# Attention-phase schedule: placement of the interleaved projection pieces, an early small-weight split, and the order of compressed-weight and output work on ACT and DVE

A Trainium2 kernel in raw Bass, reviewed for correctness before it was run.

## The reference

~~~python
import numpy as np
import jax
import jax.numpy as jnp
from jax import lax
D_MODEL = 1024
BATCH = 1
SEQ = 512
DEPTH = 2
EPS = 1e-6
ROPE_THETA = 10000.0
NEG = -1e30
TINY = 1e-30
Q_BLOCK = 128
NSA_HEADS = 8
NSA_KV_GROUPS = 2
NSA_HEAD_DIM = 64
CMP_BLOCK = 32
CMP_STRIDE = 16
CMP_HIDDEN = 4 * NSA_HEAD_DIM
SLC_BLOCK = 64
SLC_TOPK = 16
N_LOCAL_FORCED = 2
FORCE_BONUS = 1e4
SLC_Q_BLOCK = 64
WINDOW = 512
MLA_HEADS = 8
MLA_Q_LORA = 256
MLA_KV_LORA = 128
MLA_NOPE = 64
MLA_ROPE = 32
MLA_V = 64
D_FF = 4 * D_MODEL
NSA_Q_COLS = NSA_HEADS * NSA_HEAD_DIM
NSA_KV_COLS = 2 * NSA_KV_GROUPS * NSA_HEAD_DIM
NSA_GATE_COLS = 3 * NSA_HEADS
IN_SPLITS = (NSA_Q_COLS, NSA_KV_COLS, NSA_KV_COLS, NSA_KV_COLS, NSA_GATE_COLS,
             MLA_Q_LORA, MLA_KV_LORA, MLA_ROPE, D_MODEL, D_MODEL)
IN_COLS = sum(IN_SPLITS)
kernel_name = 'hybrid_nsa_mla_gated_block'
def rms_norm(x, g):
    xf = x.astype(jnp.float32)
    y = xf * lax.rsqrt(jnp.mean(xf * xf, axis=-1, keepdims=True) + EPS)
    return (y * g.astype(jnp.float32)).astype(x.dtype)
def rope(x, pos):
    d = x.shape[-1]
    inv = ROPE_THETA ** (-jnp.arange(0, d, 2, dtype=jnp.float32) / d)
    ang = pos.astype(jnp.float32)[:, None] * inv[None, :]
    cos, sin = jnp.cos(ang), jnp.sin(ang)
    x1, x2 = jnp.split(x.astype(jnp.float32), 2, axis=-1)
    out = jnp.concatenate([x1 * cos - x2 * sin, x1 * sin + x2 * cos], axis=-1)
    return out.astype(x.dtype)
def masked_softmax(s, mask):
    sf = jnp.where(mask, s.astype(jnp.float32), NEG)
    m = jnp.max(sf, axis=-1, keepdims=True)
    e = jnp.where(mask, jnp.exp(sf - m), 0.0)
    p = e / jnp.maximum(jnp.sum(e, axis=-1, keepdims=True), TINY)
    return p.astype(s.dtype)
def split_cols(t):
    offsets = np.cumsum(np.array(IN_SPLITS))[:-1].tolist()
    return jnp.split(t, offsets, axis=-1)
def overlap_matrix(n_cmp, n_slc):
    start = np.arange(n_cmp) * CMP_STRIDE
    sel = np.arange(n_slc) * SLC_BLOCK
    lo = np.maximum(start[:, None], sel[None, :])
    hi = np.minimum(start[:, None] + CMP_BLOCK, sel[None, :] + SLC_BLOCK)
    return (np.clip(hi - lo, 0, None) / CMP_BLOCK).astype(np.float32)
_gather_bg = jax.vmap(jax.vmap(lambda t, i: t[i]))
def nsa_attention(q_flat, kv_cmp, kv_slc, kv_win, gate_logits, cmp_pe, cmp_w1, cmp_w2, pos):
    B, S, _ = q_flat.shape
    G, R, hd = NSA_KV_GROUPS, NSA_HEADS // NSA_KV_GROUPS, NSA_HEAD_DIM
    scale = hd ** -0.5
    q = rope(q_flat.reshape(B, S, G, R, hd).transpose(0, 2, 3, 1, 4), pos)
    def split_kv(kv):
        a = kv.reshape(B, S, 2, G, hd).transpose(2, 0, 3, 1, 4)
        return rope(a[0], pos), a[1]
    k_c, v_c = split_kv(kv_cmp)
    k_s, v_s = split_kv(kv_slc)
    k_w, v_w = split_kv(kv_win)
    n_cmp = (S - CMP_BLOCK) // CMP_STRIDE + 1
    blk_idx = jnp.arange(n_cmp)[:, None] * CMP_STRIDE + jnp.arange(CMP_BLOCK)[None, :]
    def compress(t, j):
        tb = t[:, :, blk_idx] + cmp_pe[j]
        h = jax.nn.silu(tb.reshape(B, G, n_cmp, CMP_BLOCK * hd) @ cmp_w1[j])
        return h @ cmp_w2[j]
    kc = compress(k_c, 0)
    vc = compress(v_c, 1)
    cmp_end = jnp.arange(n_cmp) * CMP_STRIDE + CMP_BLOCK - 1
    cmp_mask = cmp_end[None, :] <= pos[:, None]
    s_cmp = jnp.einsum('bgrsd,bgnd->bgrsn', q, kc) * scale
    p_cmp = masked_softmax(s_cmp, cmp_mask)
    o_cmp = jnp.einsum('bgrsn,bgnd->bgrsd', p_cmp, vc)
    n_slc = S // SLC_BLOCK
    k_top = min(SLC_TOPK, n_slc)
    ov = jnp.asarray(overlap_matrix(n_cmp, n_slc))
    imp = jnp.einsum('bgrsn,nj->bgsj', p_cmp.astype(jnp.float32), ov)
    blk = jnp.arange(n_slc)[None, :]
    cur = (pos // SLC_BLOCK)[:, None]
    causal = blk <= cur
    forced = (blk == 0) | ((cur - blk >= 0) & (cur - blk < N_LOCAL_FORCED))
    score = jnp.where(causal, imp + jnp.where(forced, FORCE_BONUS, 0.0), NEG)
    vals, sel_idx = lax.top_k(score, k_top)
    sel_ok = vals > 0.5 * NEG
    QS = SLC_Q_BLOCK
    nq = S // QS
    qc = jnp.moveaxis(q.reshape(B, G, R, nq, QS, hd), 3, 0)
    ic = jnp.moveaxis(sel_idx.reshape(B, G, nq, QS, k_top), 2, 0)
    okc = jnp.moveaxis(sel_ok.reshape(B, G, nq, QS, k_top), 2, 0)
    pc = pos.reshape(nq, QS)
    def slc_block(args):
        qb, ib, okb, tb = args
        tok = (ib[..., None] * SLC_BLOCK + jnp.arange(SLC_BLOCK)).reshape(
            ib.shape[:-1] + (ib.shape[-1] * SLC_BLOCK,))
        kg = _gather_bg(k_s, tok)
        vg = _gather_bg(v_s, tok)
        mask = jnp.repeat(okb, SLC_BLOCK, axis=-1) & (tok <= tb[:, None])
        s = jnp.einsum('bgrqd,bgqtd->bgrqt', qb, kg) * scale
        p = masked_softmax(s, mask[:, :, None])
        return jnp.einsum('bgrqt,bgqtd->bgrqd', p, vg)
    o_slc = lax.map(slc_block, (qc, ic, okc, pc))
    o_slc = jnp.moveaxis(o_slc, 0, 3).reshape(B, G, R, S, hd)
    nb = S // Q_BLOCK
    pad = ((0, 0), (0, 0), (WINDOW, 0), (0, 0))
    band = jnp.arange(nb)[:, None] * Q_BLOCK + jnp.arange(Q_BLOCK + WINDOW)[None, :]
    kband = jnp.moveaxis(jnp.pad(k_w, pad)[:, :, band], 2, 0)
    vband = jnp.moveaxis(jnp.pad(v_w, pad)[:, :, band], 2, 0)
    kpos = band - WINDOW
    qw = jnp.moveaxis(q.reshape(B, G, R, nb, Q_BLOCK, hd), 3, 0)
    pw = pos.reshape(nb, Q_BLOCK)
    def win_block(args):
        qb, kb, vb, tq, tk = args
        diff = tq[:, None] - tk[None, :]
        mask = (tk[None, :] >= 0) & (diff >= 0) & (diff < WINDOW)
        s = jnp.einsum('bgrqd,bgkd->bgrqk', qb, kb) * scale
        p = masked_softmax(s, mask)
        return jnp.einsum('bgrqk,bgkd->bgrqd', p, vb)
    o_win = lax.map(win_block, (qw, kband, vband, pw, kpos))
    o_win = jnp.moveaxis(o_win, 0, 3).reshape(B, G, R, S, hd)
    g = jax.nn.sigmoid(gate_logits).reshape(B, S, 3, G, R).transpose(2, 0, 3, 4, 1)[..., None]
    o = g[0] * o_cmp + g[1] * o_slc + g[2] * o_win
    return o.transpose(0, 3, 1, 2, 4).reshape(B, S, NSA_HEADS * hd)
def mla_attention(cq, ckv, k_rope_raw, q_norm, kv_norm, w_uq, w_ukv, pos):
    B, S, _ = cq.shape
    H = MLA_HEADS
    dq = MLA_NOPE + MLA_ROPE
    q = (rms_norm(cq, q_norm) @ w_uq).reshape(B, S, H, dq).transpose(0, 2, 1, 3)
    q = jnp.concatenate([q[..., :MLA_NOPE], rope(q[..., MLA_NOPE:], pos)], axis=-1)
    kv = (rms_norm(ckv, kv_norm) @ w_ukv).reshape(B, S, H, MLA_NOPE + MLA_V).transpose(0, 2, 1, 3)
    k_nope, v = kv[..., :MLA_NOPE], kv[..., MLA_NOPE:]
    k_pe = rope(k_rope_raw[:, None], pos)
    k = jnp.concatenate([k_nope, jnp.broadcast_to(k_pe, (B, H, S, MLA_ROPE))], axis=-1)
    scale = dq ** -0.5
    nb = S // Q_BLOCK
    qc = jnp.moveaxis(q.reshape(B, H, nb, Q_BLOCK, dq), 2, 0)
    pc = pos.reshape(nb, Q_BLOCK)
    def blk(args):
        qb, tq = args
        s = jnp.einsum('bhqd,bhkd->bhqk', qb, k) * scale
        p = masked_softmax(s, tq[:, None] >= pos[None, :])
        return jnp.einsum('bhqk,bhkd->bhqd', p, v)
    o = jnp.moveaxis(lax.map(blk, (qc, pc)), 0, 2).reshape(B, H, S, MLA_V)
    return o.transpose(0, 2, 1, 3).reshape(B, S, H * MLA_V)
def setup_inputs(seed: int = 0) -> dict:
    key = jax.random.key(seed)
    ks = jax.random.split(key, 20)
    L = DEPTH
    hd = NSA_HEAD_DIM
    def nrm(k, shape, scale):
        return jax.random.normal(k, shape, jnp.float32) * scale
    def gain(k, shape):
        return 1.0 + nrm(k, shape, 0.02)
    return {
        'x': nrm(ks[0], (BATCH, SEQ, D_MODEL), 1.0),
        'attn_norm': gain(ks[1], (L, D_MODEL)),
        'w_in': nrm(ks[2], (L, D_MODEL, IN_COLS), D_MODEL ** -0.5),
        'cmp_pe': nrm(ks[3], (L, 2, CMP_BLOCK, hd), 0.1),
        'cmp_w1': nrm(ks[4], (L, 2, CMP_BLOCK * hd, CMP_HIDDEN), (CMP_BLOCK * hd) ** -0.5),
        'cmp_w2': nrm(ks[5], (L, 2, CMP_HIDDEN, hd), CMP_HIDDEN ** -0.5),
        'nsa_w_o': nrm(ks[6], (L, NSA_Q_COLS, D_MODEL), NSA_Q_COLS ** -0.5),
        'mla_q_norm': gain(ks[7], (L, MLA_Q_LORA)),
        'mla_kv_norm': gain(ks[8], (L, MLA_KV_LORA)),
        'mla_w_uq': nrm(ks[9], (L, MLA_Q_LORA, MLA_HEADS * (MLA_NOPE + MLA_ROPE)), MLA_Q_LORA ** -0.5),
        'mla_w_ukv': nrm(ks[10], (L, MLA_KV_LORA, MLA_HEADS * (MLA_NOPE + MLA_V)), MLA_KV_LORA ** -0.5),
        'mla_w_o': nrm(ks[11], (L, MLA_HEADS * MLA_V, D_MODEL), (MLA_HEADS * MLA_V) ** -0.5),
        'w_out': nrm(ks[12], (L, D_MODEL, D_MODEL), D_MODEL ** -0.5),
        'mlp_norm': gain(ks[13], (L, D_MODEL)),
        'w_up': nrm(ks[14], (L, D_MODEL, D_FF), D_MODEL ** -0.5),
        'w_down': nrm(ks[15], (L, D_FF, D_MODEL), D_FF ** -0.5),
        'final_norm': gain(ks[16], (D_MODEL,)),
    }
def reference(x, attn_norm, w_in, cmp_pe, cmp_w1, cmp_w2, nsa_w_o, mla_q_norm, mla_kv_norm,
              mla_w_uq, mla_w_ukv, mla_w_o, w_out, mlp_norm, w_up, w_down, final_norm):
    S = x.shape[1]
    pos = jnp.arange(S, dtype=jnp.int32)
    for l in range(DEPTH):
        xn = rms_norm(x, attn_norm[l])
        (nsa_q, kv_c, kv_s, kv_w, nsa_g, cq, ckv, k_rope_raw,
         gate_a, gate_b) = split_cols(xn @ w_in[l])
        o_a = nsa_attention(nsa_q, kv_c, kv_s, kv_w, nsa_g, cmp_pe[l], cmp_w1[l], cmp_w2[l], pos)
        o_b = mla_attention(cq, ckv, k_rope_raw, mla_q_norm[l], mla_kv_norm[l],
                            mla_w_uq[l], mla_w_ukv[l], pos)
        merged = (jax.nn.sigmoid(gate_a) * (o_a @ nsa_w_o[l])
                  + jax.nn.sigmoid(gate_b) * (o_b @ mla_w_o[l]))
        x = x + merged @ w_out[l]
        hn = rms_norm(x, mlp_norm[l])
        x = x + jnp.square(jax.nn.relu(hn @ w_up[l])) @ w_down[l]
    return rms_norm(x, final_norm)
_drawn_inputs = setup_inputs
def setup_inputs(seed=0):
    import zlib
    import numpy as np
    out = dict(_drawn_inputs(seed))
    spreads = {}
    factors = {'attn_norm': 8.0,
     'cmp_pe': 2.711,
     'mla_q_norm': 8.0,
     'mla_kv_norm': 8.0,
     'final_norm': 2.846}
    for name, (base, spread) in spreads.items():
        noise = np.random.default_rng([zlib.crc32(name.encode()), seed]).standard_normal(out[name].shape)
        drawn = base * np.exp(spread * noise) if base else spread * noise
        out[name] = jnp.asarray(drawn.astype(out[name].dtype))
    for name, factor in factors.items():
        out[name] = (out[name] * factor).astype(out[name].dtype)
    return out
~~~

## The kernel before

This version passed the check below.

Parts that the change does not touch are left out, as marked.

~~~python
from contextlib import ExitStack
import concourse.bass as bass
from concourse import mybir
F32 = mybir.dt.float32
R32 = mybir.dt.float32r
BF16 = mybir.dt.bfloat16
ACT = mybir.ActivationFunctionType
ALU = mybir.AluOpType
AX = mybir.AxisListType
P = 128
L = 2
S = 512
D = 1024
KT = D // P
QT = S // P
HD = 64
HEADS = 8
PAIRS = HEADS // 2
N_CMP = (S - 32) // 16 + 1
NC = 32
EPS = 1e-6
TINY = 1e-30
NSA_SCALE = HD ** -0.5
MLA_SCALE = 96 ** -0.5
NGATE = 2 * KT
PREFIX = [("KC", 0), ("VC", 0), ("KS", 0), ("V", 0), ("KW", 0), ("V", 1), ("Q", 0), ("CQ", 0), ("Q", 1), ("CQ", 1),
          ("W1", 0), ("CQ", 2), ("W1", 1), ("Q", 2), ("W1", 2), ("MISC", 0), ("W1", 3), ("Q", 3), ("W1", 4), ("GATE", 0),
          ("GATE", 1), ("W1", 5), ("W2K", 0), ("GATE", 2), ("W1", 6), ("GATE", 3), ("W1", 7), ("GATE", 4), ("W2V", 0)]
FIRST_GATE, EARLY = 5, 12
DURING = [("GATE", i) for i in range(FIRST_GATE, EARLY)] + [("MLA", 0)] + [("GATE", i) for i in range(EARLY, NGATE)]
LATE = [("MLA", 1), ("MLA", 2), ("WA", 0), ("MLA", 3), ("WA", 1), ("WA", 2), ("WA", 3)]
UNITS = PREFIX + DURING + LATE
UNIT = {item: u for u, item in enumerate(UNITS)}
U_WB = len(UNITS)
U_OUT = U_WB + KT // 2
U_MLP = U_OUT + KT
QUARTERS = 4
U_QUARTER = 2 * KT
NU = U_MLP + QUARTERS * U_QUARTER
SMALL_UNITS = ("W1", "W2K", "W2V")
SMALL = [u for u, item in enumerate(UNITS) if item[0] in SMALL_UNITS]
BIG = [u for u in range(NU) if u not in SMALL]
SN = {u: n for n, u in enumerate(SMALL)}
BN = {u: b for b, u in enumerate(BIG)}
NS, NB = len(SMALL), len(BIG)
BN.update({NU + b: NB + b for b in range(2)})
SMALL_AT = {("Q", 1): [0], ("CQ", 1): [1], ("CQ", 2): [2], ("Q", 2): [3], ("MISC", 0): [4], ("Q", 3): [5],
            ("GATE", 1): [7], ("GATE", 2): [8], ("GATE", 3): [9]}
def earlier(u):
    if u in SN:
        return SMALL[SN[u] - 2] if SN[u] >= 2 else -1
    return BIG[BN[u] - 2] if BN[u] >= 2 else BN[u] - 2
WUSED0 = 2
NSA_JOBS = [(t, e, br, qt) for t in range(PAIRS) for e in range(2) for br in range(2) for qt in reversed(range(QT))]
MLA_JOBS = [(t, e, 0, qt) for t in range(PAIRS) for e in range(2) for qt in reversed(range(QT))]
JOBS = NSA_JOBS + MLA_JOBS
NJ, NSA_NJ = len(JOBS), len(NSA_JOBS)
NHP = NJ // QT
NHEAD = 2 * HEADS
PT_STEP = 384
PT_LEN = 3 * PT_STEP + S
LAG_SUM, LAG_T, LAG_SPLIT, LAG_PV, LAG_O = 2, 4, 5, 6, 7
STEPS = NJ + LAG_O + 2
LATE_AT = {STEPS - 5: [0, 2], STEPS - 4: [1, 3], STEPS - 3: [4, 5]}
LATE_ROW = {m: j + 1 for m, j in ((2, NJ - 5), (3, NJ - 4), (4, NJ - 3), (5, NJ - 1))}
PROB_ROWS = [0, 1, 2, 3, 6]
PIECES = 4
FILL = {i: [] for i in range(STEPS)}
FILL[10].append((("WT", 0), 0))
FILL[12].append((("WT", 1), 0))
for n in range(len(DURING) * PIECES):
    at = max(n - 1, 0) if n < PIECES else n - 1 + n // PIECES if n < 3 * PIECES else 14 + (n - 3 * PIECES) * 6 // 5
    FILL[at].append((DURING[n // PIECES], n % PIECES))
for item, steps in ((("MLA", 1), (65, 66, 67, 71)), (("MLA", 2), (73, 74, 75, 78)), (("WA", 0), (76, 77, 79, 80)),
                    (("MLA", 3), (81, 82, 83, 86)), (("WA", 1), (84, 85, 87, 88)), (("WA", 2), (90, 91, 93, 94)),
                    (("WA", 3), (96, 97, 98, 99))):
    for piece, i in enumerate(steps):
        FILL[i].append((item, piece))
FIRST_STEP = {item: min(i for i in FILL if (item, 0) in FILL[i]) for item in DURING + LATE}
LAST_STEP = {item: max(i for i in FILL if any(item == x for x, _ in FILL[i])) for item in DURING + LATE}
SPLIT_STEP = {}
for u in range(UNIT[DURING[0]] + 1, U_WB + 2):
    SPLIT_STEP[u] = max(FIRST_STEP[UNITS[u - 1]] if u <= U_WB else 0,
                        max([LAST_STEP.get(UNITS[v], -1) + 1 for v in BIG if v < min(u, U_WB) and (u - v) % 2 == 0], default=0))
def tile_of(item, piece):
    name, i = item
    if name == "MLA":
        return [("MQ", i, 0), ("MQ", i, 1), ("MK", i, 0), ("MV", i, 0)][piece]
    if name == "WA":
        return ("A", 2 * i + piece // 2)
    return item
def ends(item, piece):
    return not (item[0] == "GATE" and piece < PIECES - 1 or item[0] == "WA" and piece % 2 == 0)
FIRST_TILES = [("KC", 0), ("VC", 0), ("KS", 0), ("KW", 0), ("Q", 0), ("CQ", 0), ("Q", 1), ("CQ", 1), ("CQ", 2), ("Q", 2),
               ("CM", 0), ("MISC", 0), ("CB", 0), ("CB", 1), ("GT", 0), ("Q", 3), ("HT", 0), ("GATE", 0), ("GATE", 1),
               ("W2K", 0), ("GATE", 2), ("CS", 0), ("GATE", 3), ("CS", 1), ("GATE", 4), ("HT", 1), ("W2V", 0)]
ENDED = [(i, tile_of(*piece)) for i in range(STEPS) for piece in FILL[i] if ends(*piece)]
TILES = FIRST_TILES + [t for _, t in ENDED]
TILE = {t: g for g, t in enumerate(TILES)}
G_OUT = len(TILES)
G_MLP = G_OUT + KT
NG = G_MLP + QUARTERS * U_QUARTER
GFREE0 = KT + 4
EMPTY = {}
for i, t in ENDED:
    EMPTY[t] = max([i + 1] + list(EMPTY.values()))
EMPTY_AT = {i: [t for t in EMPTY if EMPTY[t] == i] for i in range(-2, STEPS + 1)}
BANK = {t: g % 4 for g, t in enumerate(FIRST_TILES)}
for t in (("HT", 1), ("W2V", 0), ("WT", 0), ("WT", 1)):
    BANK[t] = 5
shared = [t for _, t in ENDED if t[0] != "WT"]
for n, t in enumerate(shared):
    BANK[t] = (n + 1 + BANK["GATE", FIRST_GATE - 1]) % 2
LAST_BANKS = [0, 1, 4, 5]
BANKS = [BANK[t] for t in TILES] + [LAST_BANKS[n % 4] for n in range(NG - G_OUT)]
BEFORE = [max([h for h in range(g) if BANKS[h] == BANKS[g]],
              default=max([-len(LAST_BANKS)] + [h - NG for h in range(NG) if BANKS[h] == BANKS[g]])) for g in range(NG)]
LAST_T = [max(g for g, t in enumerate(FIRST_TILES) if BANK[t] == 2 + i) for i in range(2)]
ROPED = [("KC", 0), ("KS", 0), ("KW", 0), ("Q", 0), ("Q", 1), ("Q", 2), ("Q", 3)]
PR_ATTN, PR_MLP, PR_QN, PR_KVN, PR_PE, NPAR = 0, 8, 16, 18, 19, 51
QK_AFTER = [NSA_NJ // 2, NSA_NJ, NSA_NJ + 8, NSA_NJ + 16]
V_AFTER = [8, NSA_NJ // QT, NSA_NJ // QT + 2, NSA_NJ // QT + 4]
MHI, MLO = {}, {}
for i in range(STEPS):
    for t in EMPTY_AT[i] + EMPTY_AT[i - 1]:
        if (t[0] in ("MK", "MV")) == (t in EMPTY_AT[i]) and t[0] in ("MQ", "MK", "MV"):
            MHI[t] = len(MHI)
    for name, p in DURING + LATE:
        if name == "MLA" and p < 2:
            if FIRST_STEP[name, p] == i:
                MHI["PE", p] = len(MHI)
            if FIRST_STEP[name, p] == i - 1:
                MLO["PE", p] = len(MLO)
    for t in EMPTY_AT[i - 2]:
        if t[0] == "MQ":
            MLO[t] = len(MLO)
NMHI, NMLO = len(MHI), len(MLO)
AREA = 10240
# ... lines 139 to 149 left out
def build(nc, units, units_n, params, x_in, tables, cf32, cmasks, gates_dram, out):
    ctx = ExitStack()
    with ctx:
        def sb(name, shape, dt):
            return ctx.enter_context(nc.sbuf_tensor(name, shape, dt))
        def bank(name):
            return ctx.enter_context(nc.psum_tensor(name, [P, 512], F32))
        def sem(name):
            return ctx.enter_context(nc.semaphore(name))
# ... lines 159 to 164 left out
        with nc.sbuf_tensor("csq", [P, 3, S], F32) as csq:
            pass
        pcT = sb("pcT", [P, 2, 2, S], R32)
        with nc.sbuf_tensor("narrow", [P, 2, 2, 1024], R32) as narrow:
            with nc.sbuf_tensor("stage_n", [P, 2, 1024], F32) as stage_n:
                pass
        cn = sb("cn", [P, 2, 3, S], R32)
        on = sb("on", [P, 2, 3, S], R32)
        vblk = sb("vblk", [P, 2, 4, P], R32)
        F = sb("F", [P, 8, S], F32)
        E = sb("E", [P, 6, S], F32)
        Y = sb("Y", [P, 2, S], F32)
# ... lines 177 to 192 left out
        QS = area[:, 0:4096].rearrange("p (h n) -> p h n", h=HEADS)
        KN = area[:, 4096:8192].rearrange("p (g b c n) -> p b g c n", b=2, g=2, c=2)
        VN = area[:, 8192:10240].rearrange("p (t b g n) -> p t b g n", t=QT, b=2, g=2)
        MQ = area[:, 0:4096].rearrange("p (s e c n) -> p s e c n", s=2, e=2, c=2)
        MK = area[:, 4096:8192].rearrange("p (s e c n) -> p s e c n", s=2, e=2, c=2)
        MV = [pcT[:, 0, :, :].rearrange("p c n -> p (c n)").rearrange("p (t e n) -> p t e n", t=QT, e=2),
              area[:, 8192:9216].rearrange("p (t e n) -> p t e n", t=QT, e=2)]
        H = area[:, 0:8192].rearrange("p (c m n) -> p c m n", c=2, m=KT)
        PT = area_b[:, :].rearrange("p (s c n) -> p s c n", s=2, c=2)
        TB = area_b[:, 0:4096].rearrange("p (k j c n) -> p k j c n", k=2, j=16, c=2)
        HK = area_b[:, 4096:4352].rearrange("p (c j n) -> p c j n", c=2, j=2)
        kcmp = area_b[:, S + PT_STEP:S + PT_STEP + 4 * NC].rearrange("p (c n) -> p c n", c=2)
        HV = area_b[:, 4352:5376].rearrange("p (c j g n) -> p c j g n", c=2, j=2, g=2)
# ... lines 206 to 210 left out
        G = [bank("G0"), bank("G1")]
        SB = [bank("S0"), bank("S1")]
        TP = [bank("T0"), bank("T1")]
        O = [bank("O0"), bank("O1")]
        PS = G + TP + O
# ... lines 216 to 253 left out
        def tp_view(i, qt):
            return TP[i][:, 0:(qt + 1) * P].rearrange("p (k n) -> p k n", n=P)
        def closes(j):
            t, e, br, qt = JOBS[j]
            if qt > 0 or (j < NSA_NJ and br == 0):
                return None
            return (0 if j < NSA_NJ else HEADS) + 2 * t + e
        def o_place(n, c):
# ... lines 262 to 348 left out
        def _(pool):
# ... lines 350 to 356 left out
            with pool.Fori(0, L) as l:
# ... lines 358 to 387 left out
                def mla_key_rest(p, scaled):
                    pool.wait_ge(s_scl, l * NJ + scaled)
                    u = max(v for v in SPLIT_STEP if SPLIT_STEP[v] <= FIRST_STEP["MLA", p])
                    split_done(pool, l, u)
                    pool.wait_ge(s_mhi, l * NMHI + (MHI["PE", p] + 1))
# ... lines 393 to 422 left out
                for i in range(STEPS):
                    for u in SPLIT_STEP:
                        if SPLIT_STEP[u] == i - 1:
                            split_lo(u)
                    if i % 2 == 0 and 0 <= i - LAG_SUM < NJ:
                        scale(i - LAG_SUM)
                        scale(i - LAG_SUM + 1)
                    j = i - LAG_O - 2
                    if 0 <= j < NJ - 1 and closes(j) is not None:
                        done = [u for u in SPLIT_STEP if SPLIT_STEP[u] < i]
                        if done:
                            split_done(pool, l, max(done))
                        output_rest(closes(j), min((i - LAG_SUM) // 2 * 2 + 2, NJ))
                    for p in range(2):
                        if FIRST_STEP["MLA", p] == i - 1:
                            mla_key_rest(p, (i - LAG_SUM) // 2 * 2 + 2)
                    for m in range(KT):
                        if EMPTY["A", m] == i + 4:
                            load_gate(m)
                    for t in EMPTY_AT[i - 2]:
                        if t[0] == "GATE":
                            store_gate(t[1])
# ... lines 445 to 460 left out
        def _(act):
# ... lines 462 to 485 left out
            with act.Fori(0, L) as l:
# ... lines 487 to 540 left out
                def c_square(c):
                    emptied(("CQ", c))
                    act.activation(csq[:, c, :], E[:, c, :], ACT.Square).then_inc(s_csq, 1)
                def c_root():
# ... lines 545 to 580 left out
                def compressed_exp(i):
                    act.wait_ge(s_kpe, l + 1)
                    act.wait_ge(s_cmax, l * 2 + (i + 1))
                    act.activation(E[:, 3 + i, :], F[:, 4 + i, :], ACT.Exp).then_inc(s_cexp, 1)
                def compressed_hi(gr):
                    act.wait_ge(s_cT, l * 2 + (gr + 1))
                    act.activation(pcT[:, gr, 0, :], g_tile(("WT", gr))[:, :], ACT.Copy).then_inc(s_cThi, 1)
                def probs_hi(j):
                    hp, qt = j // QT, JOBS[j][3]
# ... lines 590 to 633 left out
                for u, item in enumerate(PREFIX):
                    name, i = item
                    if u in BN and item != ("GATE", FIRST_GATE - 1):
                        split_hi(l, BIG[BN[u] + 2])
                    if u == 0:
# ... lines 639 to 648 left out
                    if item == ("V", 1):
                        v_hi()
                        k_hi(1)
                    if item == ("CQ", 0):
                        q_hi(0)
                    if item == ("CQ", 1):
                        q_hi(1)
                    if name == "CQ":
                        c_square(i)
                    if item == ("Q", 2):
                        c_root()
                    if name == "MISC":
                        q_hi(2)
                        swap_key()
                    if item == ("Q", 3):
                        nsa_gates()
                        hidden_copy(0)
                        hidden_tanh(0)
                    if item in ROPED:
                        swap(ROPED.index(item))
                    if item == ("GATE", 0):
                        hidden_hi(0)
                        split_hi(l, UNIT["W2K", 0])
                        q_hi(3)
                    if item == ("GATE", 2):
                        kc_hi()
                    if item == ("W1", 7):
                        hidden_copy(1)
                        hidden_tanh(1)
                    if name == "GATE":
                        gate_tanh(i)
                    for n in SMALL_AT.get(item, []):
                        split_hi(l, SMALL[n])
                act.wait_ge(s_cspread, l * 2 + 2)
                for i in range(STEPS):
                    if 0 <= i - LAG_SPLIT < NJ:
                        probs_hi(i - LAG_SPLIT)
                    for t in EMPTY_AT[i]:
                        if t[0] == "MK":
                            mla_k(t[1])
                        if t[0] == "MV":
                            mla_v(t[1])
                    if i < NJ:
                        exps(i)
                    if i == 0:
                        hidden_hi(1)
                    if i in (2, 4):
                        compressed_exp(i // 4)
                    if i == 3:
                        vc_hi()
                    for t in EMPTY_AT[i]:
                        if t[0] == "WT":
                            compressed_hi(t[1])
                    for t in EMPTY_AT[i - 1]:
                        if t[0] == "GATE":
                            gate_tanh(t[1])
                        if t[0] == "MQ":
                            mla_q(t[1], t[2])
                    j = i - LAG_O
                    if 0 <= j < NJ and closes(j) is not None:
                        output_hi(j, closes(j))
                    for u in SPLIT_STEP:
                        if SPLIT_STEP[u] == i:
                            split_hi(l, u)
                    for p in range(PAIRS):
                        if FIRST_STEP["MLA", p] == i:
                            mla_begin(p)
                    if 10 <= i < 13:
                        c_hi(i - 10)
                for m in range(KT):
                    if m % 2 == 0:
                        split_hi(l, U_WB + m // 2 + 2)
                    act.wait_ge(s_mg, l * KT + (m + 1))
                    act.activation(H[:, 0, m, :], F[:, 6 + m % 2, :], ACT.Copy).then_inc(s_mghi, 1)
                for m in range(KT):
                    split_hi(l, U_OUT + m + 2)
                    square(l * 2 + 1, m, l * NG + (G_OUT + m + 1 + GFREE0), par[:, PR_MLP + m:PR_MLP + m + 1])
                def up(f):
                    for m in range(KT):
                        if isinstance(f, int) and m == 0:
                            root(l * 2 + 1)
                        split_hi(l, U_MLP + m + 2, f)
                        if isinstance(f, int) and m == 0:
                            spread(l * 2 + 1)
                        act.wait_ge(s_gfree, l * NG + f * U_QUARTER + (G_MLP + m + 1 + GFREE0))
                        act.activation(H[:, 0, m, :], Y[:, m % 2, :], ACT.Square).then_inc(s_hhi, 1)
                up(0)
                with act.Fori(0, QUARTERS - 1) as f:
                    for m in range(KT):
                        split_hi(l, U_MLP + KT + m + 2, f)
                    up(f + 1)
                for m in range(KT):
# ... lines 741 to 745 left out
        def _(dve):
# ... lines 747 to 779 left out
            with dve.Fori(0, L) as l:
# ... lines 781 to 832 left out
                def key_products():
                    own(("MISC", 0))
                    dve.tensor_tensor(kpe[64:128, :], E[64:128, 5, :], tabM[64:128, :], ALU.mult).then_inc(s_pe1, 1)
                def key_sum():
# ... lines 837 to 894 left out
                def compressed_max(i):
                    dve.wait_ge(s_cs, l * 2 + (i + 1))
                    sc = g_tile(("CS", i))[:, :].rearrange("p (a n) -> p a n", n=NC)
                    chain.mark(dve.tensor_reduce(small[:, i, 0:16], sc, AX.X, ALU.max, negate=True))
                    chain.wait()
                    dve.wait_ge(s_kl, l * 2 + 2)
# ... lines 901 to 905 left out
                def compressed_weights(i, part):
# ... lines 907 to 913 left out
                    elif part == 1:
                        chain.wait()
                        chain.mark(dve.tensor_reduce(tot, e3, AX.X, ALU.add))
                        chain.wait()
                        chain.mark(dve.tensor_scalar(tot, tot, TINY, None, ALU.max))
                        chain.wait()
                        chain.mark(dve.reciprocal(tot, tot))
# ... lines 921 to 928 left out
                def compressed_lo(gr):
                    dve.wait_ge(s_cThi, l * 2 + (gr + 1))
                    dve.tensor_tensor(pcT[:, gr, 1, :], g_tile(("WT", gr))[:, :], pcT[:, gr, 0, :], ALU.subtract)\
                        .then_inc(s_gfree, 1)
                def max_of(i):
                    w = (JOBS[i][3] + 1) * P
                    dve.wait_ge(s_scores, l * NJ + (i + 1))
                    dve.tensor_reduce(nmx[:, i % 4:i % 4 + 1], SB[i % 2][:, 0:w], AX.X, ALU.max, negate=True)\
                        .then_inc(s_max, 1)
                def sums_of(j):
                    dve.wait_ge(s_exp, l * NJ + (j + 2))
                    dve.reciprocal(rsum[:, j % 8:j % 8 + 2], sums[:, j % 4:j % 4 + 2]).then_inc(s_rsum, 1)
                def probs_lo(j):
                    slot, qt = (j // QT) % 2, JOBS[j][3]
                    dve.wait_ge(s_phi, l * NJ + (j + 1))
                    dve.tensor_tensor(pt_view(slot, 1, qt), tp_view(j % 2, qt), pt_view(slot, 0, qt), ALU.subtract)\
                        .then_inc(s_plo, 1)
                def output_lo(n):
                    half_ = slice(64 * (n % 2), 64 * (n % 2) + 64)
                    dve.wait_ge(s_ohi, l * NHEAD + (n + 1))
# ... lines 949 to 992 left out
                dve.tensor_copy(par[:, 0:PR_QN], par_all[:, bass.ds(l * NPAR, PR_QN)])
                dve.tensor_scalar(par[:, PR_QN:PR_KVN], par_all[:, bass.ds(l * NPAR + PR_QN, 2)], MLA_SCALE, None, ALU.mult)
                dve.tensor_copy(par[:, PR_KVN:NPAR], par_all[:, bass.ds(l * NPAR + PR_KVN, NPAR - PR_KVN)]).then_inc(s_par, 1)
                dve.wait_ge(s_par, l + 1)
                norm_diagonals(l * 2)
                for u, item in enumerate(PREFIX):
# ... lines 999 to 1006 left out
                    if name == "VC":
                        evac(item, item, E[:, 0, :])
                    if name == "CQ":
                        if i == 0:
                            dve.wait_ge(s_cc, l * 2 + 2)
                        if i == 1:
                            dve.wait_ge(s_tb, l * 2 + 2)
                        evac(item, item, E[:, i, :])
                    if name == "MISC":
                        evac(item, item, E[:, 5, :])
                        key_products()
# ... lines 1018 to 1021 left out
                    if name == "GATE":
                        if i >= 2:
                            dve.wait_ge(s_gst[i % 2], l * (16 * KT) + 16 * (i // 2))
                        evac(item, item, Y[:, i % 2, :])
                    if 0 < u and u in BN and item != ("GATE", FIRST_GATE - 1):
                        split_lo(l, BIG[BN[u] + 2])
                    if name == "VC":
# ... lines 1029 to 1032 left out
                        blocks(1)
                    if name == "KW":
                        blocks_lo(1)
                    if item == ("V", 1):
                        v_lo()
                    if item == ("CQ", 0):
                        q_lo(0)
                    if item == ("CQ", 1):
                        q_lo(1)
                    if item == ("W1", 2):
                        c_diagonals()
                    if name == "MISC":
                        q_lo(2)
                        key_sum()
                        for c in range(3):
                            c_norm(c)
                    if item == ("Q", 3):
                        nsa_gates()
                        hidden_sum(0)
                        hidden(0)
                    if item in ROPED:
                        rotated(ROPED.index(item))
                    if item == ("GATE", 0):
                        split_lo(l, UNIT["W2K", 0])
                        q_lo(3)
                    if item == ("W1", 7):
                        hidden_sum(1)
                        hidden(1)
                    if item in (("GATE", 3), ("GATE", 4)):
                        compressed_max(i - 3)
                    for n in SMALL_AT.get(item, []):
                        split_lo(l, SMALL[n])
                for i in range(STEPS):
                    if i < NJ:
                        max_of(i)
                    if i % 2 == 0 and 0 <= i - LAG_SUM < NJ:
                        sums_of(i - LAG_SUM)
                    if 0 <= i - LAG_SPLIT < NJ:
                        probs_lo(i - LAG_SPLIT)
                    j = i - LAG_O - 1
                    if 0 <= j < NJ and closes(j) is not None:
                        output_lo(closes(j))
                    if i == 0:
                        hidden_lo(1)
                    if i == 3:
                        vc_lo()
                    for t in EMPTY_AT[i]:
                        name = t[0]
                        if name == "WT":
                            compressed_lo(t[1])
                        if name == "GATE":
                            dve.wait_ge(s_gst[t[1] % 2], l * (16 * KT) + 16 * (t[1] // 2))
                            evac(t, t, Y[:, t[1] % 2, :])
                        if name == "MQ":
                            mla_rotate(t[1], t[2])
                        if name == "MK":
                            mla_k(t[1])
                        if name == "MV":
                            mla_v(t[1])
                        if name == "A":
                            gated_half(t[1])
                    if 4 <= i < 10:
                        compressed_weights((i - 4) // 3, (i - 4) % 3)
                    if 11 <= i < 14:
                        c_lo(i - 11)
                for m in range(KT):
                    if m % 2 == 0:
                        dve.wait_ge(s_first, l * 8 + (4 + m // 2 + 1))
                    else:
                        dve.wait_ge(s_wused, l * NU + (U_WB + m // 2 + 1 + WUSED0))
                    late_gate_here(dve, l, m)
                    dve.scalar_tensor_tensor(F[:, 4 + m % 2, :], late_gate[m % 6], 1.0, b_tile(m)[:, :], ALU.add, ALU.mult)\
                        .then_inc(s_mab, 1)
                    if m > 0:
                        merged_lo(m - 1)
                    if m == KT - 2:
                        split_lo(l, U_OUT + 1)
                    dve.wait_ge(s_mab, l * KT + (m + 1))
                    own(("A", m))
                    dve.tensor_tensor(F[:, 6 + m % 2, :], F[:, 4 + m % 2, :], half_out[m], ALU.add).then_inc(s_mg, 1)
                merged_lo(KT - 1)
                for m in range(KT):
                    dve.wait_ge(s_wused, l * NU + (U_OUT + m + 1 + WUSED0))
                    dve.scalar_tensor_tensor(x[:, m, :], last_tile(m)[:, :], 0.5, x[:, m, :], ALU.mult, ALU.add)\
                        .then_inc(s_gfree, 1)
                    split_lo(l, U_OUT + m + 2)
                    norm_sum(l * 2 + 1, m, par[:, PR_MLP + m:PR_MLP + m + 1])
                def up(f):
                    for m in range(KT):
                        if isinstance(f, int) and m == 0:
                            norm_diagonals(l * 2 + 1)
                            split_lo(l, U_MLP + m + 2, f)
                            dve.wait_ge(s_rs, l * 2 + 2)
                        dve.wait_ge(s_wused, l * NU + f * U_QUARTER + (U_MLP + m + 1 + WUSED0))
                        dve.scalar_tensor_tensor(Y[:, m % 2, :], last_tile(m)[:, :], 0.0, rs[:, :], ALU.max, ALU.mult)\
                            .then_inc(s_gfree, 1)
                        if not (isinstance(f, int) and m == 0):
                            split_lo(l, U_MLP + m + 2, f)
                        dve.wait_ge(s_hhi, l * (QUARTERS * KT) + f * KT + (m + 1))
                        dve.wait_ge(s_hsq, l * (QUARTERS * KT) + f * KT + (m + 1))
                        dve.tensor_tensor(H[:, 1, m, :], F[:, m % 2, :], H[:, 0, m, :], ALU.subtract).then_inc(s_hlo, 1)
# ... lines 1134 to 1151 left out
        def _(pe):
# ... lines 1153 to 1158 left out
            def rows(t, k):
                return lambda c: t[:, c, k, :]
            def tile(dst, u, t, first=None):
                for k in range(KT):
                    if first is not None:
                        first(k)
                    ins = three(dst, wtile(u, k), rows(t, k), k == 0, k == KT - 1)
# ... lines 1166 to 1175 left out
            with pe.Fori(0, L) as l:
# ... lines 1177 to 1180 left out
                def emptied(t):
                    pe.wait_ge(s_gfree, l * NG + (TILE[t] + 1 + GFREE0))
                def project(item, first=None):
                    unit(UNIT[item])
                    free(item)
                    tile(g_tile(item)[:, :], UNIT[item], xg, first)
                def values_of(hf):
                    u = UNIT["V", hf]
                    unit(u)
                    for tt in range(QT):
                        dst = SB[tt // 2][:, 256 * (tt % 2):256 * (tt % 2) + 256]
                        for k in range(4):
                            a, b = rows(xg, 4 * hf + k), wtile(u, k, 256)
                            cols = slice(tt * P, (tt + 1) * P)
                            pe.matmul(dst, a(0)[:, cols], b(0), start=hf == 0 and k == 0 and tt % 2 == 0, stop=False,
                                      skip_group_check=True)
                            pe.matmul(dst, a(0)[:, cols], b(1), start=False, stop=False, skip_group_check=True)
                            ins = pe.matmul(dst, a(1)[:, cols], b(0), start=False, stop=hf == 1 and k == 3,
                                            skip_group_check=True)
                    ins.then_inc(s_wused, 1)
# ... lines 1201 to 1208 left out
                def hidden(i):
# ... lines 1210 to 1213 left out
                    for c in range(4):
                        j = 4 * (i % 4) + c
                        for b in range(2):
                            ins = pe.matmul(O[kind][:, 0:256], TB[:, kind, j, :, :].rearrange("p c n -> p (c n)"), wtile(u, c, 256)(b),
                                            start=j == 0 and b == 0, stop=j == 15 and b == 1)
                    ins.then_inc(s_wused, 1)
                def hidden_T(kind):
# ... lines 1221 to 1244 left out
                def compressed_scores(i, piece):
# ... lines 1246 to 1251 left out
                    for h in (2 * (piece % 4), 2 * (piece % 4) + 1):
                        for c in range(2):
                            pe.matmul(dst[:, q2 * 256 + h * NC:q2 * 256 + (h + 1) * NC],
                                      QS[:, h, qt * P:(qt + 1) * P], kcmp[:, c, (h // 4) * NC:(h // 4 + 1) * NC],
                                      start=(piece == 0 and h == 0 and c == 0), stop=False, skip_group_check=True)
                    if piece % 4 == 3:
                        ins = pe.matmul(dst[:, q2 * 256:(q2 + 1) * 256], identb,
# ... lines 1259 to 1262 left out
                def weights_T(gr):
                    free(("WT", gr))
                    pe.wait_ge(s_cw, l * 2 + 2)
                    for qt in range(QT):
                        cols = (qt % 2) * 256 + gr * P
                        ins = pe.transpose(g_tile(("WT", gr))[:, qt * P:(qt + 1) * P], E[:, 3 + qt // 2, cols:cols + P],
                                           ident)
                    ins.then_inc(s_cT, 1)
# ... lines 1271 to 1285 left out
                def gate(i, piece):
# ... lines 1287 to 1290 left out
                    for k in (2 * piece, 2 * piece + 1):
                        ins = three(dst, wtile(u, k), rows(xg, k), k == 0, k == KT - 1)
                    if piece == PIECES - 1:
                        ins.then_inc(s_wused, 1)
                def mla(p, piece):
# ... lines 1296 to 1312 left out
                def gate_ahead(i):
                    project(("GATE", i), (lambda k: compressed_scores(i - 3, k)) if i in (3, 4) else None)
                for item in PREFIX:
                    name, i = item
# ... lines 1317 to 1332 left out
                    elif name == "VC":
                        project(item, lambda k: spread(l * 2) if k == 5 else None)
                    else:
                        project(item)
                    if item == ("Q", 2):
                        c_mean_squares()
                    if item == ("MISC", 0):
                        c_spread(0)
                        c_spread(1)
# ... lines 1342 to 1371 left out
                def values(j):
# ... lines 1373 to 1375 left out
                    dst = O[n % 2]
                    opens = kt == QT - 1 and br == 0
                    pe.wait_ge(s_plo, l * NJ + (j + 1))
                    if opens and n == 1:
                        emptied(("WT", 1))
                    if opens and n >= 2:
                        pe.wait_ge(s_ofree, l * NHEAD + (n - 1))
                    if opens and not nsa and e == 0:
                        emptied(("MV", t, 0))
                    if nsa and br == 1 and kt == 0:
                        gr, b = t // 2, 2 * (t % 2) + e
                        emptied(("WT", gr))
                        for c in range(2):
                            pe.matmul(dst[:, :], vblk[:, gr, b, :], pcT[:, gr, c, :], start=False, stop=False,
                                      skip_group_check=True)
                    v = VN[:, kt, br, t // 2, :] if nsa else MV[t % 2][:, kt, e, :]
                    for c in range(2):
                        ins = pe.matmul(dst[:, kt * P:S], v, PT[:, slot, c, kt * S:(kt + 1) * S - kt * P],
                                        start=opens and c == 0, stop=closes(j) is not None and c == 1,
                                        skip_group_check=True)
                    if kt == 0:
# ... lines 1397 to 1476 left out
                def up(f):
                    for m in range(KT):
                        u = U_MLP + m
                        split_done(pe, l, u, f)
                        pe.wait_ge(s_gfree, l * NG + f * U_QUARTER + (G_MLP + m + 1 + GFREE0 - 4))
                        before = None
                        if isinstance(f, int) and m == 0:
                            before = lambda k: pe.wait_ge(s_xlo, l * 16 + (8 + k + 1))
                        if isinstance(f, int) and m == 1:
                            before = lambda k: spread(l * 2 + 1) if k == 5 else None
                        tile(last_tile(m)[:, :], u, xg, before)
                        if isinstance(f, int) and m == 0:
                            mean_square(l * 2 + 1)
                def down(f):
                    for m in range(KT):
# ... lines 1492 to 1494 left out
                        tile(last_tile(m)[:, :], u, H,
                             (lambda k: pe.wait_ge(s_hlo, l * (QUARTERS * KT) + f * KT + (k + 1))) if m == 0 else None)
                up(0)
                with pe.Fori(0, QUARTERS - 1) as f:
# ... lines 1499 to 1507 left out
def _units(w):
# ... lines 1509 to 1512 left out
    for l in range(L):
# ... lines 1514 to 1525 left out
        put(UNIT["VC", 0], _columns(wi, r(640, 768)))
        put(UNIT["MISC", 0], _columns(wi, np.concatenate([r(1280, 1304), r(1264, 1304), r(1688, 1720), r(1704, 1720), r(1688, 1704)])))
        for t in range(2):
            put(UNIT["CQ", t], _columns(wi, r(1304 + 128 * t, 1432 + 128 * t)))
# ... lines 1530 to 1581 left out
def kernel(**inputs):
# ... lines 1583 to 1594 left out
    ins = {k: nc.dram_tensor(k, v.shape, mb.dt.from_np(v.dtype), kind="ExternalInput").ap() for k, v in arrays.items()}
    gates = nc.dram_tensor("gates", (2 * KT, P, S), mb.dt.float32, kind="Internal").ap()
    out = nc.dram_tensor("out", (KT, P, S), mb.dt.float32, kind="ExternalOutput").ap()
# ... lines 1598 to 1601 left out
~~~

## The change

The change packs the gate projections that fill the tensor engine's idle time more densely into the first attention steps, using an explicit `FIRST_STEPS` table and a new spacing for the remaining pieces. The split of the first compression weight unit moves one item earlier, to `("CQ", 0)`. ACT copies the transposed compressed weights before that step's exponentials. DVE empties the projection tiles before it finishes a head's output, so that PSUM banks return to the tensor engine sooner.

~~~diff
--- before.py
+++ after.py
@@ -43,9 +43,9 @@
 SN = {u: n for n, u in enumerate(SMALL)}
 BN = {u: b for b, u in enumerate(BIG)}
 NS, NB = len(SMALL), len(BIG)
 BN.update({NU + b: NB + b for b in range(2)})
-SMALL_AT = {("Q", 1): [0], ("CQ", 1): [1], ("CQ", 2): [2], ("Q", 2): [3], ("MISC", 0): [4], ("Q", 3): [5],
+SMALL_AT = {("CQ", 0): [0], ("CQ", 1): [1], ("CQ", 2): [2], ("Q", 2): [3], ("MISC", 0): [4], ("Q", 3): [5],
             ("GATE", 1): [7], ("GATE", 2): [8], ("GATE", 3): [9]}
 def earlier(u):
     if u in SN:
         return SMALL[SN[u] - 2] if SN[u] >= 2 else -1
@@ -64,13 +64,14 @@
 LATE_AT = {STEPS - 5: [0, 2], STEPS - 4: [1, 3], STEPS - 3: [4, 5]}
 LATE_ROW = {m: j + 1 for m, j in ((2, NJ - 5), (3, NJ - 4), (4, NJ - 3), (5, NJ - 1))}
 PROB_ROWS = [0, 1, 2, 3, 6]
 PIECES = 4
+FIRST_STEPS = [0, 0, 1, 1, 2, 2, 3, 4, 5, 6, 7, 8]
 FILL = {i: [] for i in range(STEPS)}
 FILL[10].append((("WT", 0), 0))
 FILL[12].append((("WT", 1), 0))
 for n in range(len(DURING) * PIECES):
-    at = max(n - 1, 0) if n < PIECES else n - 1 + n // PIECES if n < 3 * PIECES else 14 + (n - 3 * PIECES) * 6 // 5
+    at = FIRST_STEPS[n] if n < 3 * PIECES else 10 + (n - 3 * PIECES) * 13 // 10
     FILL[at].append((DURING[n // PIECES], n % PIECES))
 for item, steps in ((("MLA", 1), (65, 66, 67, 71)), (("MLA", 2), (73, 74, 75, 78)), (("WA", 0), (76, 77, 79, 80)),
                     (("MLA", 3), (81, 82, 83, 86)), (("WA", 1), (84, 85, 87, 88)), (("WA", 2), (90, 91, 93, 94)),
                     (("WA", 3), (96, 97, 98, 99))):
@@ -687,8 +688,11 @@
                         if t[0] == "MK":
                             mla_k(t[1])
                         if t[0] == "MV":
                             mla_v(t[1])
+                    for t in EMPTY_AT[i]:
+                        if t[0] == "WT":
+                            compressed_hi(t[1])
                     if i < NJ:
                         exps(i)
                     if i == 0:
                         hidden_hi(1)
@@ -696,10 +700,9 @@
                         compressed_exp(i // 4)
                     if i == 3:
                         vc_hi()
                     for t in EMPTY_AT[i]:
-                        if t[0] == "WT":
-                            compressed_hi(t[1])
+                        pass
                     for t in EMPTY_AT[i - 1]:
                         if t[0] == "GATE":
                             gate_tanh(t[1])
                         if t[0] == "MQ":
@@ -1068,11 +1071,8 @@
                     if i % 2 == 0 and 0 <= i - LAG_SUM < NJ:
                         sums_of(i - LAG_SUM)
                     if 0 <= i - LAG_SPLIT < NJ:
                         probs_lo(i - LAG_SPLIT)
-                    j = i - LAG_O - 1
-                    if 0 <= j < NJ and closes(j) is not None:
-                        output_lo(closes(j))
                     if i == 0:
                         hidden_lo(1)
                     if i == 3:
                         vc_lo()
@@ -1090,8 +1090,11 @@
                         if name == "MV":
                             mla_v(t[1])
                         if name == "A":
                             gated_half(t[1])
+                    j = i - LAG_O - 1
+                    if 0 <= j < NJ and closes(j) is not None:
+                        output_lo(closes(j))
                     if 4 <= i < 10:
                         compressed_weights((i - 4) // 3, (i - 4) % 3)
                     if 11 <= i < 14:
                         c_lo(i - 11)
~~~

## The check

The check is the build for the chip, then a run in the instruction-level simulator with its race detector on. The run must end, and the outputs must be finite and agree with the reference within bounds. The ways it can end:

A. it passes
B. a data race: two accesses to the same memory (SBUF, PSUM or DRAM) that nothing orders, a PSUM bank conflict among them
C. a semaphore race: a wait that different increments can meet, or an increment or clear that is not ordered with a wait and can change what the wait sees
D. deadlock or hang: instructions wait on each other for ever, whether the build finds the cycle, the simulator stops, or the run times out
E. NaN or inf turns up in an output or on the way
F. wrong values: finite, but they differ from the reference by more than the check allows
G. a read of memory that was never written or still holds another tile's data, or an access out of bounds
H. the build refuses the kernel: no space, an operand or instruction that the hardware rules do not allow, or a check of the builder such as low-precision accumulation
I. the chip stops the program with an error

## The review, before the run

**Fill steps, recomputed.** `DURING` is GATE5..11, MLA0, GATE12..15.
- New steps: GATE5 0,0,1,1; GATE6 2,2,3,4; GATE7 5–8; GATE8 10–13; GATE9 15,16,17,19; GATE10 ends at 24; GATE11 ends at 29.
- MLA0 has n = 28..31, giving 30, 32, 33, 34. It was 33, 34, 35, 36.
- So `EMPTY["MV",0,0]` moves from 37 to 35.

**Weight splits: safe.** `SPLIT_STEP` for units 30..41 becomes 0, 2, 5, 10, 15, 20, 25, 30, 36, 41, 46, 51. Each comes after the last use of the unit two before and ahead of the unit's own first step (2, 5, 10, 15, ...).

**`s_gfree` order: untidy but harmless.** GATE5 is now emptied at DVE step 2. `vc_lo()` stays at step 3 and presumably frees W2V, which stands before GATE5 in `TILES`, so those two increments swap.
- GATE7's bank wait and `gate_tanh(5)` need the second of the two, so both releases are covered.
- On ACT, `vc_hi()` precedes `gate_tanh(5)` in step 3, so there is no cycle.
- WT0 reuses W2V's bank only at step 10, after `s_cw` and after PE's GATE7 wait at step 5.
- A similar swap of W2V and GATE5 in `s_wused` depends on lines not shown. `exps(3)` ahead of `vc_hi` would probably still order the read.

**Gate staging `Y`: safe.** GATE7 is emptied at step 9 and needs GATE5's store, issued at Pool step 4. GATE8 at 14 needs GATE6's store at Pool step 7.

**`compressed_hi` before `exps`: safe.** At step 11 it waits for PE's step-10 transpose, which needs nothing from ACT beyond step 10.

**`output_lo` later: safe.** An NSA head closing at job j is finished at DVE step j+8. The accumulator is next opened at PE step j+15, or j+11 for the last NSA head and for MLA heads.

**`SMALL_AT`: safe.** ACT and DVE share the table. W1 piece 0 has no earlier small unit in its layer.

**MLA queries and keys, p = 0: tight.** `QK_AFTER[0]` is 32 scores, and ACT reaches `mla_begin(0)` at step 30. Scores of job 31 need only `exps(29)`, so PE can still supply them.

**MLA values, p = 0: least trust.** `MV[0]` is `pcT[:, 0, :, :]`, the compressed probabilities of group 0.
- They are read in `values(j)` by `pe.matmul(dst[:, :], vblk[:, gr, b, :], pcT[:, gr, c, :], ...)` when `br == 1 and kt == 0`.
- The last reader for group 0 is t=1, e=1, br=1, qt=0, which is job 16+8+4+3 = 31.
- That matches `V_AFTER[0] = 8`: eight groups of four jobs must be through `values` before `mla_v(0)` may overwrite `pcT`. The body of `mla_v` is hidden, but this hazard requires the wait.

Trace ACT at step 35.
- It runs `probs_hi(30)`, then `mla_v(0)` from `EMPTY_AT[35]`, and waits for `values(31)`.
- PE's `values(31)` waits on `pe.wait_ge(s_plo, l * NJ + (j + 1))`, which is 32.
- DVE's `probs_lo(31)` waits on `dve.wait_ge(s_phi, l * NJ + (j + 1))`, also 32.
- That increment comes from ACT's `probs_hi(31)`, which is at step 31+`LAG_SPLIT` = 36, behind the blocked `mla_v(0)`.

The cycle is ACT 35 → PE `values(31)` → DVE `probs_lo(31)` → ACT 36. No other engine can break it. With the old schedule ACT was at step 37, already past `probs_hi(32)`, so the wait could be met. Step 36 would also work, and 35 is one too early.

The other pairs keep their margin: MV1 is emptied at 72 against `values(63)` at PE step 69, MV2 at 79 against 77, and MV3 at 87 against 85. If ACT did not wait at all, the overwrite would race with job 31's read of `pcT`.

Numerics are unchanged. No new shape or dtype appears.

Chances: A 8%, B 5%, C 3%, D 80%, E 1%, F 1%, G 1%, H 1%, I 0%.

Forecast: D

## The result

The version deadlocked.

~~~text
DeadlockException: Deadlock detected!
simulate(): machine quiescent with 24 timeline(s) still parked — deadlock:
  core 0 I-10178: parked on SemWait { wait: SyncWait { sync_type: semaphore, id: 115, ant_name: Some("s_wlo0"), wait_mode: sem_ge_reg, wait_value: None, wait_reg: Some("SP_tmp_393") }, receive_overhead_ns: 0 }
  core 0 I-2401: parked on SemWait { wait: SyncWait { sync_type: semaphore, id: 190, ant_name: Some("s_pv"), wait_mode: sem_ge_reg, wait_value: None, wait_reg: Some("Activation_tmp_2397") }, receive_overhead_ns: 4 }
  core 0 I-4463: parked on SemWait { wait: SyncWait { sync_type: semaphore, id: 195, ant_name: Some("s_mhi"), wait_mode: sem_ge_reg, wait_value: None, wait_reg: Some("DVE_tmp_4460") }, receive_overhead_ns: 7 }
  core 0 I-4465: parked on DeviceAcquire { device: Engine { engine: DVE, component: WAIT_STAGE }, role: OTHER, parts: DeviceParts { mask: 65535, mode: 0 } }
  core 0 I-7415: parked on DeviceAcquire { device: Engine { engine: PE, component: WAIT_STAGE }, role: OTHER, parts: DeviceParts { mask: 65535, mode: 0 } }
  core 0 I-7415: parked on SemWait { wait: SyncWait { sync_type: semaphore, id: 184, ant_name: Some("s_exp"), wait_mode: sem_ge_reg, wait_value: None, wait_reg: Some("PE_tmp_7412") }, receive_overhead_ns: 29 }
  core 0 I-7416: parked on DeviceAcquire { device: Engine { engine: PE, component: WAIT_STAGE }, role: OTHER, parts: DeviceParts { mask: 65535, mode: 0 } }
  core 0 I-7417: parked on DeviceAcquire { device: Engine { engine: PE, component: WAIT_STAGE }, role: OTHER, parts: DeviceParts { mask: 65535, mode: 0 } }
  core 0 I-7418: parked on DeviceAcquire { device: Engine { engine: PE, component: WAIT_STAGE }, role: OTHER, parts: DeviceParts { mask: 65535, mode: 0 } }
  core 0 I-7419: parked on DeviceAcquire { device: Engine { engine: PE, component: WAIT_STAGE }, role: OTHER, parts: DeviceParts { mask: 65535, mode: 0 } }
  core 0 I-7420: parked on DeviceAcquire { device: Engine { engine: PE, component: WAIT_STAGE }, role: OTHER, parts: DeviceParts { mask: 65535, mode: 0 } }
  core 0 I-7421: parked on DeviceAcquire { device: Engine { engine: PE, component: WAIT_STAGE }, role: OTHER, parts: DeviceParts { mask: 65535, mode: 0 } }
  core 0 I-7422: parked on DeviceAcquire { device: Engine { engine: PE, component: WAIT_STAGE }, role: OTHER, parts: DeviceParts { mask: 65535, mode: 0 } }
  core 0 I-988: parked on SemWait { wait: SyncWait { sync_type: semaphore, id: 185, ant_name: Some("s_rsum"), wait_mode: sem_ge_reg, wait_value: None, wait_reg: Some("Pool_tmp_985") }, receive_overhead_ns: 8 }
[cut]
~~~

## The repair

A later version passed the same check. Against the failing version:

~~~diff
--- before.py
+++ after.py
@@ -64,19 +64,19 @@
 LATE_AT = {STEPS - 5: [0, 2], STEPS - 4: [1, 3], STEPS - 3: [4, 5]}
 LATE_ROW = {m: j + 1 for m, j in ((2, NJ - 5), (3, NJ - 4), (4, NJ - 3), (5, NJ - 1))}
 PROB_ROWS = [0, 1, 2, 3, 6]
 PIECES = 4
 FIRST_STEPS = [0, 0, 1, 1, 2, 2, 3, 4, 5, 6, 7, 8]
 FILL = {i: [] for i in range(STEPS)}
 FILL[10].append((("WT", 0), 0))
 FILL[12].append((("WT", 1), 0))
 for n in range(len(DURING) * PIECES):
-    at = FIRST_STEPS[n] if n < 3 * PIECES else 10 + (n - 3 * PIECES) * 13 // 10
+    at = FIRST_STEPS[n] if n < 3 * PIECES else 10 + (n - 3 * PIECES) * 11 // 8
     FILL[at].append((DURING[n // PIECES], n % PIECES))
 for item, steps in ((("MLA", 1), (65, 66, 67, 71)), (("MLA", 2), (73, 74, 75, 78)), (("WA", 0), (76, 77, 79, 80)),
                     (("MLA", 3), (81, 82, 83, 86)), (("WA", 1), (84, 85, 87, 88)), (("WA", 2), (90, 91, 93, 94)),
                     (("WA", 3), (96, 97, 98, 99))):
     for piece, i in enumerate(steps):
         FILL[i].append((item, piece))
 FIRST_STEP = {item: min(i for i in FILL if (item, 0) in FILL[i]) for item in DURING + LATE}
 LAST_STEP = {item: max(i for i in FILL if any(item == x for x, _ in FILL[i])) for item in DURING + LATE}
 SPLIT_STEP = {}
~~~

## Why

**The fault.** The new formula `10 + (n - 3 * PIECES) * 13 // 10` moves the first MLA value tile two steps earlier. The four pieces of `("MLA", 0)` are n = 28..31, because seven gates stand before it in `DURING`. Under the new formula they fall on steps 30, 32, 33 and 34, and under the old one on 33, 34, 35 and 36. `ends` is true for every MLA piece, so `EMPTY["MV", 0, 0]` drops from 37 to 35.

`MV[0]` lies in `pcT[:, 0, :, :]`. PE reads that region in `values(j)` when `nsa and br == 1 and kt == 0`. Group 0 covers pairs 0 and 1, so its last reader is job 16 + 8 + 4 + 3 = 31. `V_AFTER[0]` is 8, and eight groups of four jobs end with that same job. The body of `mla_v` and the increment of `s_pv` are left out above. With these numbers, the natural reading is that `mla_v(0)` waits on `s_pv` until `values(31)` is done.

**Code order of waiter and holder.** In ACT's step 35, `probs_hi(30)` comes first, then `mla_v(0)`, then `exps(35)`. `probs_hi(31)` follows in step 36. In DVE's step 35, `max_of(35)` and `probs_lo(30)` come first, then its own `mla_v(0)`. `sums_of(34)` and `probs_lo(31)` follow in step 36. By `LAG_PV` = 6, `values(31)` belongs to PE's step 37.

**Who waits for whom.**
- ACT stops in `mla_v(0)` on `s_pv`, which needs `values(31)`.
- DVE stops in its `mla_v(0)` on `s_mhi`, which ACT's `mla_v(0)` raises.
- PE stops on `s_exp`. The likely place is the scores of job 37. They reuse the score bank of job 35 (`SB[i % 2]`), and `exps(35)` stands behind ACT's blocked `mla_v(0)`.
- Pool stops on `s_rsum`, which fits `sums_of(34)` standing behind DVE's wait.

`values(31)` cannot run in any case. It needs `s_plo` at 32, so `probs_lo(31)`, so `probs_hi(31)`, and both stand behind the two `mla_v(0)` calls. SP's wait on `s_wlo0` looks like a weight load held up downstream.

**The repair.** It changes one line, to `* 11 // 8`. The pieces now fall on 32, 33, 34 and 36, and `EMPTY["MV", 0, 0]` is 37 again. ACT then issues `probs_hi(31)`, `exps(35)` and `exps(36)` before `mla_v(0)`, and DVE issues `probs_lo(31)` before its own. The wait on `s_pv` can be met, so this cures the order of the program and does not merely quiet the check. 37 is exactly 31 + `LAG_PV`.

`FIRST_STEPS`, the `SMALL_AT` entry, the earlier `compressed_hi` and the later `output_lo` all stay in the passing version. None of them is enough to cause the deadlock.

**Not settled.** The repair also shifts gates 8 to 15 and the query and key pieces, so the run does not isolate the value tile. The places of the parked waits are inferred from semaphore names and step counts. Whether 36 would be late enough depends on PE's order within a step, which is left out; it was not run.

## On a chip

The same hang would occur on a chip, because the cycle lies in the engines' own instruction order and semaphore waits. This rests on the code and on the Trainium skill's page on debugging hangs, which lists an unsatisfiable set of semaphore waits as a cause; no chip run is shown.

## The review in hindsight

The review was right in both letter and cause. The deciding step was to work out `EMPTY["MV",0,0]` as 35 and set it against job 31, the last reader of `pcT` group 0. It then placed `probs_hi(31)` at ACT step 36, "behind the blocked `mla_v(0)`".

The chain it traced is a true dependency cycle, but two of its engines stop elsewhere. It put PE at the `s_plo` wait of `values(31)` and DVE at the `s_phi` wait of `probs_lo(31)`. The tool shows PE on `s_exp` and DVE on `s_mhi`. Two printed facts fit that, though the body of `mla_v` and PE's order within a step are left out. DVE calls its own `mla_v(t[1])` for the same `EMPTY_AT[35]` tile, one step before `probs_lo(31)`. ACT's `exps(i)` stands after `mla_v` within the step.

"Step 36 would also work" was stated without support. At 36, `exps(36)` would be behind the wait, so the answer turns on how far ahead PE issues scores, which is in lines left out. The repair went to 37, and 36 was not run.

## What to carry to other kernels

When filler work in a software-pipelined loop is packed more densely, recompute the step of every consumer whose step is derived from the fill table. Where such a consumer waits for an old buffer to be drained, check that everything the drain still needs from the waiting engine stands earlier in that engine's code. Here the last reading job plus the pipeline lag is 37: emptying the value tile at 35 hung, while 37 passed in both the old and the repaired schedule, and 36 was not run.
